# A change to a kernel

A Trainium2 kernel in Tile. Each change is traced through the code before it is run; then its result is given, and at the end why.

## The inputs

From the reference program:

~~~python
D_MODEL = 1024
BATCH = 1
SEQ = 512
DEPTH = 2
CHUNK = 64
MEM_LEN = 256
POOL_GROUPS = 4
POOL_WINDOWS = (2, 4, 8, 16)
POOL_WIDTH = D_MODEL // 2
POOL_GC = POOL_WIDTH // POOL_GROUPS
N_HEADS = 8
HEAD_DIM = 64
ATTN_WIDTH = N_HEADS * HEAD_DIM
IDX_HEADS = 8
IDX_DIM = 64
TOPK_MAX = 256
Q_BLOCK = 128
ATTN_SCALE = HEAD_DIM ** -0.5
IDX_W_SCALE = (IDX_DIM ** -0.5) * (IDX_HEADS ** -0.5)
MEM_HEADS = 4
MEM_HEAD_DIM = 128
MEM_WIDTH = MEM_HEADS * MEM_HEAD_DIM
MEM_SCALE = MEM_HEAD_DIM ** -0.5
N_BRANCH = 3
REL_BUCKETS = 32
REL_MAX_DIST = 1024
EPS = 1e-6
NEG = -1e30
IN_SPLITS = (POOL_WIDTH, POOL_WIDTH,
             ATTN_WIDTH, ATTN_WIDTH, ATTN_WIDTH, ATTN_WIDTH,
             IDX_HEADS * IDX_DIM, IDX_DIM, IDX_HEADS,
             MEM_WIDTH, MEM_WIDTH,
             N_BRANCH * D_MODEL)
IN_COLS = sum(IN_SPLITS)
kernel_name = "hybrid_pool_dsa_mem_gated_trunk"
_drawn_inputs = setup_inputs
def setup_inputs(seed: int = 0) -> dict:
    key = jax.random.key(seed)
    ks = jax.random.split(key, 14)
    f32 = jnp.float32
    nrm = lambda k, shape, scale: jax.random.normal(k, shape, f32) * scale
    return {
        "x": nrm(ks[0], (BATCH, SEQ, D_MODEL), 1.0),
        "mem": nrm(ks[1], (BATCH, MEM_LEN, D_MODEL), 1.0),
        "norm_g": 1.0 + nrm(ks[2], (DEPTH, D_MODEL), 0.02),
        "w_in": nrm(ks[3], (DEPTH, D_MODEL, IN_COLS), D_MODEL ** -0.5),
        "pool_w": nrm(ks[4], (DEPTH, POOL_GROUPS, POOL_GC, POOL_GC), POOL_GC ** -0.5),
        "pool_scale": 1.0 + nrm(ks[5], (DEPTH, POOL_WIDTH), 0.02),
        "mem_norm_g": 1.0 + nrm(ks[6], (DEPTH, D_MODEL), 0.02),
        "w_mem_kv": nrm(ks[7], (DEPTH, D_MODEL, 2 * MEM_WIDTH), D_MODEL ** -0.5),
        "w_branch": nrm(ks[8], (DEPTH, N_BRANCH, POOL_WIDTH, D_MODEL), POOL_WIDTH ** -0.5),
        "w_out": nrm(ks[9], (DEPTH, D_MODEL, D_MODEL), D_MODEL ** -0.5),
        "rel_bias": nrm(ks[10], (REL_BUCKETS, N_HEADS), 0.5),
        "final_g": 1.0 + nrm(ks[11], (D_MODEL,), 0.02),
    }
def setup_inputs(seed=0):
    import zlib
    import numpy as np
    out = dict(_drawn_inputs(seed))
    spreads = {}
    factors = {'norm_g': 3.569, 'pool_scale': 6.372, 'mem_norm_g': 8.0, 'final_g': 2.829}
    for name, (base, spread) in spreads.items():
        noise = np.random.default_rng([zlib.crc32(name.encode()), seed]).standard_normal(out[name].shape)
        drawn = base * np.exp(spread * noise) if base else spread * noise
        out[name] = __import__('jax').numpy.asarray(drawn.astype(out[name].dtype))
    for name, factor in factors.items():
        out[name] = (out[name] * factor).astype(out[name].dtype)
    return out
~~~

## The kernel

This version passes the check below.

~~~python
from contextlib import ExitStack
import numpy as np
import concourse.bass as bass
import concourse.tile as tile
from concourse import mybir
from concourse.masks import make_identity
from concourse._compat import with_exitstack
F32 = mybir.dt.float32
F32R = mybir.dt.float32r
AF = mybir.ActivationFunctionType
ALU = mybir.AluOpType
AX = mybir.AxisListType
PSUM = bass.MemoryType.PSUM
DRAM = bass.MemoryType.DRAM
P = 128
D = 1024
S = 512
M = 256
DEPTH = 2
KT = D // P
H = 8
DH = 64
MH = 4
TOPK = 128
NQ = S // P
EPS = 1e-6
NEG = -1e30
TAKEN = -3e38
ATTN_SCALE = 64 ** -0.5
IDX_W_SCALE = (64 ** -0.5) * (8 ** -0.5)
MEM_SCALE = 128 ** -0.5
NREL = 640
C_PU, C_PZ, C_AQ, C_AK, C_AV, C_AZ = 0, 512, 1024, 1536, 2048, 2560
C_IQ, C_IK, C_MQ, C_MZ, C_G = 3072, 3584, 3656, 4168, 4680
TILED = (("iq", C_IQ, 4), ("mq", C_MQ, 4), ("pu", C_PU, 4), ("aq", C_AQ, 4), ("ak", C_AK, 4),
         ("mz", C_MZ, 4), ("pz", C_PZ, 4), ("az", C_AZ, 4), ("g0", C_G, 8), ("g1", C_G + 1024, 8),
         ("g2", C_G + 2048, 8))
TILE_AT = {}
_n = 0
for _name, _c, _k in TILED:
    TILE_AT[_name] = _n
    _n += _k
N_TILED = _n
G_NORM, G_MEM, G_POOL, G_FINAL = 0, 8, 16, 40
@with_exitstack
def kernel_body(
    ctx: ExitStack,
    tc: tile.TileContext,
    xT: bass.AP,
    memT: bass.AP,
    small: bass.AP,
    w_tiled: bass.AP,
    w_idx: bass.AP,
    w_av: bass.AP,
    w_pool: bass.AP,
    w_mk: bass.AP,
    w_mv: bass.AP,
    w_br: bass.AP,
    w_out: bass.AP,
    rel_bias: bass.AP,
    onehot: bass.AP,
    out: bass.AP,
):
    nc = tc.nc
    V, A, G, T = nc.vector, nc.scalar, nc.gpsimd, nc.tensor
    cpool = ctx.enter_context(tc.tile_pool(name="cpool", bufs=1))
    keep = ctx.enter_context(tc.tile_pool(name="keep", bufs=1))
    wpool = ctx.enter_context(tc.tile_pool(name="wpool", bufs=3))
    work = ctx.enter_context(tc.tile_pool(name="work", bufs=2))
    dram = ctx.enter_context(tc.tile_pool(name="dram", bufs=1, space=DRAM))
    psum = ctx.enter_context(tc.tile_pool(name="psum", bufs=1, space=PSUM))
    count = [0]
    on_pe, on_pool, on_act, on_dve, on_sp = [], [], [], [], []
    def matmul(*a, **kw):
        on_pe[:] = [T.matmul(*a, **kw)]
    def behind_pe():
        return tc.issue_after(on_pe[0].ins)
    def nm(base):
        count[0] += 1
        return f"{base}_{count[0]}"
    N_S2 = 56
    SH1, PUMP1, PUMP2 = 0, 2, 9
    IQ_AT = (2, 3)
    MS = (2, 4, 5)
    def s2(base, dt=F32, shape=(P, S)):
        return work.tile(list(shape), dt, tag="s2", name=nm(base), bufs=N_S2)
    def wide(base):
        return work.tile([P, 1280], F32, tag="wide", name=nm(base), bufs=3)
    def small_tile(base, shape, dt=F32, bufs=6):
        return work.tile(list(shape), dt, tag=base, name=nm(base), bufs=bufs)
    PSUM_BUFS = {"pj": 3, "at": 2, "tr": 2, "pv": 1}
    def bank(tag, shape=(P, S)):
        return psum.tile(list(shape), F32, tag=tag, name=nm(tag), bufs=PSUM_BUFS[tag])
    def pj():
        return bank("pj")
    ident = cpool.tile([P, P], F32, tag="ident", name="ident")
    make_identity(nc, ident)
    ones = cpool.tile([P, 1], F32, tag="ones", name="ones")
    G.memset(ones, 1.0)
    mhalf = cpool.tile([P, 4], F32, tag="mhalf", name="mhalf")
    G.memset(mhalf, -0.5)
    warm = cpool.tile([P, 4], F32, tag="warm", name="warm")
    mask0 = cpool.tile([P, P], F32, tag="mask0", name="mask0")
    G.memset(mask0, 0.0)
    G.memset(mask0[0:64, 64:128], NEG)
    gains = cpool.tile([P, 48], F32, tag="gains", name="gains")
    edge = cpool.tile([P, 4, 16], F32, tag="edge", name="edge")
    for g in range(4):
        w = 2 << g
        for t in range(16):
            G.memset(edge[:, g, t:t + 1], float(np.float32(w) / np.float32(min(t + 1, w))))
    h_hi = [keep.tile([P, S], F32R, tag=f"hh{k}", name=f"hh{k}") for k in range(KT)]
    h_lo = [keep.tile([P, S], F32R, tag=f"hl{k}", name=f"hl{k}") for k in range(KT)]
    mem_row = cpool.tile([P, M], F32, tag="mem_row", name="mem_row")
    mem_col = cpool.tile([P, 4], F32, tag="mem_col", name="mem_col")
    pool_share = [0, 0]
    def sub_lo(out_lo, src, hi):
        pool_share[0] += pool_share[1]
        eng = V
        if pool_share[0] >= 4:
            pool_share[0] -= 4
            eng = G
        eng.tensor_sub(out_lo, src, hi)
    def split(hi, lo, src):
        A.copy(hi, src)
        return V.tensor_sub(lo, src, hi)
    def split_scaled(hi, lo, src, scale):
        on_act[:] = [A.mul(hi, src, scale)]
        return V.scalar_tensor_tensor(lo, src, scale, hi.bitcast(F32), op0=ALU.mult, op1=ALU.subtract)
    def chunk(src, n=1024, eng=None):
        raw = wpool.tile([P, 1024], F32, tag="wraw", name=nm("wraw"), bufs=3)
        nc.sync.dma_start(raw[:, :n], src)
        hi = wpool.tile([P, 1024], F32R, tag="whi", name=nm("whi"), bufs=3)
        lo = wpool.tile([P, 1024], F32R, tag="wlo", name=nm("wlo"), bufs=3)
        A.copy(hi[:, :n], raw[:, :n])
        if eng is None:
            sub_lo(lo[:, :n], raw[:, :n], hi[:, :n])
        else:
            eng.tensor_sub(lo[:, :n], raw[:, :n], hi[:, :n])
        return hi, lo
    def mm3(ps, w_hi, w_lo, r_hi, r_lo, start, stop):
        matmul(ps, w_hi, r_hi, start=start, stop=False)
        matmul(ps, w_hi, r_lo, start=False, stop=False)
        matmul(ps, w_lo, r_hi, start=False, stop=stop)
    def mm3v(ps, t_hi, t_lo, w_hi, w_lo, start, stop):
        matmul(ps, t_hi, w_hi, start=start, stop=False)
        matmul(ps, t_hi, w_lo, start=False, stop=False)
        matmul(ps, t_lo, w_hi, start=False, stop=stop)
    def project(c, r_hi, r_lo, nk=KT, off=0, m=P, c0=0, n=S, out=None):
        hi, lo = c
        ps = pj() if out is None else out
        for k in range(nk):
            a = slice(off + k * m, off + k * m + m)
            mm3(ps[:m, :n], hi[:, a], lo[:, a], r_hi[k][:, c0:c0 + n], r_lo[k][:, c0:c0 + n],
                k == 0, k == nk - 1)
        return ps
    def tiled(l, name, i, c0=0, n=S, out=None):
        return project(chunk(w_tiled[l, TILE_AT[name] + i]), h_hi, h_lo, c0=c0, n=n, out=out)
    def square_sums(col, sq, nb, start, stop):
        for b in range(nb):
            matmul(col[:, b:b + 1], sq[:, b * P:(b + 1) * P], ones, start=start and b == 0, stop=stop,
                     skip_group_check=True)
    def rstd_cols(col, nb, r):
        v = small_tile("rs_v", [P, 4])
        V.tensor_scalar(v[:, :nb], col[:, :nb], 1.0 / D, EPS, op0=ALU.mult, op1=ALU.add)
        on_pool[:] = [G.tensor_tensor(r[:, :nb], v[:, :nb], mhalf[:, :nb], op=ALU.pow)]
    def spread(r, nb):
        pb = bank("at")
        for b in range(nb):
            matmul(pb[:, b * P:(b + 1) * P], r[:, b:b + 1].to_broadcast([P, P]), ident,
                     start=True, stop=True)
        return pb
    def norm_add(sums, k, xk, n=S, apart=KT - 1):
        sq = s2("sq")[:, :n]
        on_act[:] = [A.activation(sq, xk, AF.Square)]
        last = on_act[0]
        if k not in (0, apart):
            last = V.tensor_add(sums[0], sums[0], sq)
        else:
            sums.append(sq)
        return last
    def norm_cols(sums, nb=NQ):
        col = bank("tr")
        for i, sq in enumerate(sums):
            square_sums(col, sq, nb, i == 0, i == len(sums) - 1)
        r = small_tile("rs_r", [P, 4])
        rstd_cols(col, nb, r)
        return r
    def norm_x(l, x, pb):
        for k in range(KT):
            hf = s2("hf")
            g = 20 * l + G_NORM + k
            V.scalar_tensor_tensor(hf, x[k], gains[:, g:g + 1], pb, op0=ALU.mult, op1=ALU.mult)
            A.copy(h_hi[k], hf)
            V.tensor_sub(h_lo[k], hf, h_hi[k])
    def load_mem(ks=range(0, KT, 2)):
        ms = []
        for k in ks:
            t = s2("mem", shape=(P, 2, M))
            on_sp[:] = [nc.sync.dma_start(t, memT[k * P:(k + 2) * P, :].rearrange("(a p) m -> p a m", p=P))]
            ms.append(t)
        return ms
    def mem_parts(l, m, k):
        hi = s2("memh", F32R, (P, 2, M))
        lo = s2("meml", F32R, (P, 2, M))
        for a in range(2):
            g = 20 * l + G_MEM + k + a
            on_dve[:] = [split_scaled(hi[:, a, :], lo[:, a, :], m[:, a, :], gains[:, g:g + 1])]
        return [hi[:, 0, :], hi[:, 1, :]], [lo[:, 0, :], lo[:, 1, :]]
    def mem_k(l, h, mh, ml, c, banks):
        if h % 2 == 0:
            banks.append(pj())
        project(c, mh, ml, n=M, out=banks[-1][:, h % 2 * M:h % 2 * M + M])
    def mem_k_norm(banks):
        fs = []
        for ps in banks:
            fs.append(s2("mkf", shape=(P, 2, M)))
            V.tensor_mul(fs[-1], ps.rearrange("p (a m) -> p a m", a=2),
                         mem_row[:, None, :].to_broadcast([P, 2, M]))
        return fs
    def mem_k_end(fs):
        mk = []
        for f in fs:
            hi = s2("mkh", F32R, (P, 2, M))
            lo = s2("mkl", F32R, (P, 2, M))
            split(hi, lo, f)
            mk += [(hi[:, 0, :], lo[:, 0, :]), (hi[:, 1, :], lo[:, 1, :])]
        return mk
    def mem_v(l, c, b, mh, ml, part, pv):
        hi, lo = part
        for a in range(2):
            k = 2 * c + a
            w = slice(a * 512, a * 512 + 512)
            tk = slice(b * P, b * P + P)
            mm3v(pv[b], mh[k][:, tk], ml[k][:, tk], hi[:, w], lo[:, w], k == 0, k == KT - 1)
    def mem_v_end(pv):
        mv = []
        for b in range(2):
            hi = s2("mvh", F32R)
            lo = s2("mvl", F32R)
            split_scaled(hi, lo, pv[b], mem_col[:, b:b + 1])
            mv.append((hi, lo))
        return mv
    nc.scalar.dma_start(gains, small)
    A.activation(warm, mhalf, AF.Square)
    raw, hi, lo = (wpool.tile([P, 1024], t, tag=g, name=nm(g), bufs=3)
                   for t, g in ((F32, "wraw"), (F32R, "whi"), (F32R, "wlo")))
    mem0, mh, ml = [], [], []
    for i in range(2):
        c = slice(i * 512, (i + 1) * 512)
        mem0 += load_mem((4 * i,))
        nc.sync.dma_start(raw[:, c], w_mk[0, 0, :, c])
        mem0 += load_mem((4 * i + 2,))
        for k in (4 * i, 4 * i + 2):
            a, b = mem_parts(0, mem0[k // 2], k)
            mh += a
            ml += b
            if k == 4 * i:
                A.copy(hi[:, c], raw[:, c])
                V.tensor_sub(lo[:, c], raw[:, c], hi[:, c])
    first = [(hi, lo)]
    with tc.issue_after(on_sp[0].ins), tc.issue_after(on_act[0].ins), tc.issue_after(on_dve[0].ins):
        first += [chunk(w_mk[0, 1], eng=V)]
    sq = []
    for k in range(0, KT, 2):
        sq.append(s2("sq", shape=(P, 2, M)))
        G.tensor_mul(sq[-1], mem0[k // 2], mem0[k // 2])
        if k > 0:
            G.tensor_add(sq[0], sq[0], sq[-1])
    x = [s2("x") for _ in range(KT)]
    def load_x(*ks):
        for k in ks:
            last = nc.sync.dma_start(x[k], xT[k * P:(k + 1) * P, :])
        return tc.issue_after(last.ins)
    sums = []
    with load_x(0, 1):
        first.append(chunk(w_mk[0, 2], eng=V))
        behind = load_x(2, 3, 4)
    for k in range(3):
        norm_add(sums, k, x[k])
    with behind, tc.issue_after(on_act[0].ins):
        first.append(chunk(w_mk[0, 3], eng=V))
        behind = load_x(5, 6, 7)
    for k in range(3, 7):
        last = norm_add(sums, k, x[k])
    norm_add(sums, 7, x[7])
    banks, pv = [], [pj(), bank("pv")]
    mem_k(0, 0, mh, ml, first[0], banks)
    for h in (1, 2):
        with behind_pe():
            mem_k(0, h, mh, ml, first[h], banks)
    with behind_pe():
        col = bank("tr")
        for a in range(2):
            square_sums(col, sq[0][:, a, :], 2, a == 0, a == 1)
    with behind, tc.issue_after(last.ins), tc.issue_after(on_act[0].ins):
        rstd_cols(col, 2, mem_col)
        parts_v = [chunk(w_mv[0, c], eng=V) for c in range(2)]
    with behind_pe():
        mem_k(0, 3, mh, ml, first[3], banks)
    with behind_pe():
        r = norm_cols(sums)
    with behind_pe():
        mem_v(0, 0, 0, mh, ml, parts_v[0], pv)
    with behind_pe():
        pb = spread(r, NQ)
    with behind_pe():
        V.tensor_copy(mem_row, spread(mem_col, 2)[:, :M])
    with behind_pe():
        mem_v(0, 0, 1, mh, ml, parts_v[0], pv)
    mkf = mem_k_norm(banks)
    with tc.issue_after(on_pool[0].ins):
        parts_v += [chunk(w_mv[0, c], eng=G) for c in (2, 3)]
    with behind_pe():
        for c in range(1, 4):
            for b in range(2):
                mem_v(0, c, b, mh, ml, parts_v[c], pv)
    norm_x(0, x, pb)
    mk = mem_k_end(mkf)
    mv = mem_v_end(pv)
    bias_one = dram.tile([H, NREL], F32, name="bias_one")
    bias_row = dram.tile([H, P, NREL], F32, name="bias_row")
    x1 = dram.tile([D, S], F32, name="x1")
    def bias_heads():
        oh = wide("oh")[:32, :NREL]
        br = wide("br")[:H, :NREL]
        rb = small_tile("rb", [32, H], bufs=1)
        nc.sync.dma_start(oh, onehot)
        nc.sync.dma_start(rb, rel_bias)
        for i in range(2):
            c = slice(i * 320, (i + 1) * 320)
            ps = bank("at")
            matmul(ps[:H, :320], rb, oh[:, c], start=True, stop=True)
            A.copy(br[:, c], ps[:H, :320])
        nc.sync.dma_start(bias_one, br)
    def bias_rows():
        for h in range(H):
            nc.sync.dma_start(bias_row[h], bass.AP(tensor=bias_one.tensor, offset=bias_one.offset + h * NREL,
                                                   ap=[[0, P], [1, NREL]]))
    def rel_tile(h):
        e = s2("rel")
        nc.sync.dma_start(e, bass.AP(tensor=bias_row.tensor, offset=bias_row.offset + h * P * NREL + 127,
                                     ap=[[NREL - 1, P], [1, 512]]))
        return e
    background = []
    def pump(n, behind):
        n = min(n, len(background))
        if n:
            with tc.issue_after(behind.ins):
                for _ in range(n):
                    background.pop(0)()
    for l in range(DEPTH):
        pool_share[1] = 1
        ps = project(chunk(w_idx[l], 8 * 72, eng=G), h_hi, h_lo, m=72)
        ik_hi = s2("ikh", F32R)
        ik_lo = s2("ikl", F32R)
        for o in (0, 64):
            A.copy(ik_hi[o:o + 64, :], ps[0:64, :])
            V.tensor_sub(ik_lo[o:o + 64, :], ps[0:64, :], ik_hi[0:64, :])
        iw_row = s2("iwr")
        A.mul(iw_row[0:8, :], ps[64:72, :], IDX_W_SCALE)
        iw = small_tile("iw", [P, 3, 8], bufs=2)
        pt = bank("tr")
        for b in range(3):
            T.transpose(pt[:, b * 8:b * 8 + 8], iw_row[0:8, (b + 1) * P:(b + 2) * P], ident[0:8, 0:8])
        V.tensor_copy(iw.rearrange("p a b -> p (a b)"), pt[:, :24])
        def stack_pair(ps, n, scale=None):
            out2 = []
            for e in range(2):
                t = s2("stk", F32R)
                a, b = slice(64 * e, 64 * e + 64), slice(64 - 64 * e, 128 - 64 * e)
                if scale is None:
                    A.copy(t[a, :n], ps[a, :n])
                    V.tensor_sub(t[b, :n], ps[a, :n], t[a, :n])
                else:
                    A.mul(t[a, :n], ps[a, :n], scale)
                    V.scalar_tensor_tensor(t[b, :n], ps[a, :n], scale, t[a, :n].bitcast(F32),
                                           op0=ALU.mult, op1=ALU.subtract)
                out2.append(t)
            return out2
        iq = []
        for i in range(4):
            iq += stack_pair(tiled(l, "iq", i, c0=P, n=S - P, out=bank("at") if i in IQ_AT else None), S - P)
        vt = []
        pv = [pj(), pj(), pj(), bank("pv")]
        def values(c, i, part):
            hi, lo = part
            b, a = divmod(i, 2)
            k = 2 * c + a
            w = slice(a * 512, a * 512 + 512)
            tk = slice(b * P, b * P + P)
            mm3v(pv[b], h_hi[k][:, tk], h_lo[k][:, tk], hi[:, w], lo[:, w], k == 0, k == KT - 1)
        score = {}
        def index_score(qb, h):
            n = (qb + 1) * P
            if h == 0:
                score[qb] = s2("acc")
            acc = score[qb][:, :n]
            ps = bank("at")
            q = iq[h][:, (qb - 1) * P:qb * P]
            matmul(ps[:, :n], q, ik_hi[:, :n], start=True, stop=False)
            matmul(ps[:, :n], q, ik_lo[:, :n], start=False, stop=True)
            r = s2("relu")
            A.activation(r[:, :n], ps[:, :n], AF.Relu)
            w = iw[:, qb - 1, h:h + 1]
            if h == 0:
                V.tensor_scalar(acc, r[:, :n], w, None, op0=ALU.mult)
            else:
                V.scalar_tensor_tensor(acc, r[:, :n], w, acc, op0=ALU.mult, op1=ALU.add)
            if h == 7:
                G.memset(acc[0:64, n - 64:n], NEG)
        part = chunk(w_av[l, 0])
        for i in range(8):
            values(0, i, part)
        if l == 0:
            bias_heads()
        for qb in range(1, NQ):
            part = chunk(w_av[l, qb])
            for h in range(8):
                index_score(qb, h)
                values(qb, h, part)
        for b in range(NQ):
            t2 = []
            for g in range(2):
                t = s2("v", F32R, (P, 4, P))
                src = pv[b][:, g * 256:(g + 1) * 256].rearrange("p (h d) -> p h d", d=DH)
                A.copy(t[:, :, 0:64], src)
                V.tensor_sub(t[:, :, 64:128], src, t[:, :, 0:64])
                t2.append(t)
            vt.append(t2)
        def topk_round(qb, r):
            n = (qb + 1) * P
            a = score[qb]
            m8 = small_tile("m8", [P, 8])
            V.max(m8, a[:, :n])
            V.match_replace(out=a[:, :n], in_to_replace=m8, in_values=a[:, :n], imm_value=TAKEN)
        def mask_of(qb):
            n = (qb + 1) * P
            a = score[qb]
            V.tensor_scalar(a[:, :n], a[:, :n], TAKEN, NEG, op0=ALU.not_equal, op1=ALU.mult)
            G.memset(a[0:64, n - 64:n], NEG)
        for r in range(TOPK // 8):
            for qb in (1, 2, 3):
                background.append(lambda qb=qb, r=r: topk_round(qb, r))
        for qb in (1, 2, 3):
            background.append(lambda qb=qb: mask_of(qb))
        def to_keys(col_of, kb, qbs, col0, hi, lo):
            pt = bank("tr")
            for i, qb in enumerate(qbs):
                T.transpose(pt[:, i * P:(i + 1) * P], col_of(qb, kb), ident)
            n = len(qbs) * P
            A.copy(hi[:, col0:col0 + n], pt[:, :n])
            V.tensor_sub(lo[:, col0:col0 + n], pt[:, :n], hi[:, col0:col0 + n])
        def parts(base):
            return (work.tile([P, 1408], F32R, tag="pth", name=nm(base + "h"), bufs=2),
                    work.tile([P, 1408], F32R, tag="ptl", name=nm(base + "l"), bufs=2))
        y, yh, yl = {}, {}, {}
        mqs, pms, mps = {}, {}, {}
        def mq_tile(h):
            hi = s2("mqh", F32R)
            lo = s2("mql", F32R)
            mqs[h] = hi, lo
            return split(hi, lo, tiled(l, "mq", h, out=bank("at") if h == 0 else None))
        def mem_soft(h):
            mq_hi, mq_lo = mqs.pop(h)
            st = small_tile("mst", [P, 4, 4], bufs=4)
            pms[h] = []
            for g in range(2):
                ps = bank("at")
                for a in range(2):
                    tk = slice((2 * g + a) * P, (2 * g + a + 1) * P)
                    o = ps[:, a * M:(a + 1) * M]
                    matmul(o, mq_hi[:, tk], mk[h][0], start=True, stop=False)
                    matmul(o, mq_hi[:, tk], mk[h][1], start=False, stop=False)
                    matmul(o, mq_lo[:, tk], mk[h][0], start=False, stop=True)
                V.tensor_reduce(st[:, 0, 2 * g:2 * g + 2], ps.rearrange("p (a m) -> p a m", a=2),
                                op=ALU.max, axis=AX.X)
                V.tensor_scalar(st[:, 1, 2 * g:2 * g + 2], st[:, 0, 2 * g:2 * g + 2], -MEM_SCALE, None,
                                op0=ALU.mult)
                pp = s2("pm")
                for a in range(2):
                    i = 2 * g + a
                    A.activation(pp[:, a * M:(a + 1) * M], ps[:, a * M:(a + 1) * M], AF.Exp,
                                 bias=st[:, 1, i:i + 1], scale=MEM_SCALE, accum_out=st[:, 2, i:i + 1])
                V.reciprocal(st[:, 3, 2 * g:2 * g + 2], st[:, 2, 2 * g:2 * g + 2])
                for a in range(2):
                    i = 2 * g + a
                    V.tensor_scalar(pp[:, a * M:(a + 1) * M], pp[:, a * M:(a + 1) * M],
                                    st[:, 3, i:i + 1], None, op0=ALU.mult)
                    pms[h].append(pp[:, a * M:(a + 1) * M])
        def mem_turn(h):
            pm = pms.pop(h)
            hi, lo = parts("pm")
            for mb in range(2):
                to_keys(lambda qb, kb: pm[qb][:, kb * P:(kb + 1) * P], mb, range(NQ), mb * S, hi, lo)
            mps[h] = hi, lo
        def mem_mix(h):
            hi, lo = mps.pop(h)
            ps = bank("pv")
            for mb in range(2):
                w = slice(h * P, h * P + P)
                c = slice(mb * S, mb * S + S)
                mm3(ps, mv[mb][0][:, w], mv[mb][1][:, w], hi[:, c], lo[:, c], mb == 0, mb == 1)
            t = s2("ym")
            A.copy(t, ps)
            y["m", h] = t
        pw = s2("pw", shape=(P, 4, P))
        nc.sync.dma_start(pw, w_pool[l].rearrange("p (g d) -> p g d", g=4))
        pw_hi = s2("pwh", F32R, (P, 4, P))
        pw_lo = s2("pwl", F32R, (P, 4, P))
        A.copy(pw_hi, pw)
        G.tensor_sub(pw_lo, pw, pw_hi)
        pools, pls = {}, {}
        def pool_tile(g):
            ps = tiled(l, "pu", g)
            u = wide("pu")
            G.memset(u[:, 0:16], 0.0)
            A.copy(u[:, 16:16 + S], ps)
            uw = s2("uw")
            A.mul(uw, ps, float(2 << g))
            cur = u
            step = 1
            for i in range(g + 1):
                nxt = wide("ps")
                if i < g:
                    G.memset(nxt[:, 0:16], 0.0)
                G.tensor_add(nxt[:, 16:16 + S], cur[:, 16:16 + S], cur[:, 16 - step:16 + S - step])
                cur = nxt
                step *= 2
            G.tensor_mul(cur[:, 16:32], cur[:, 16:32], edge[:, g, :])
            d = s2("pd")
            G.tensor_sub(d, cur[:, 16:16 + S], uw)
            pools[g] = d
        def pool_split(g):
            hi = s2("plh", F32R)
            lo = s2("pll", F32R)
            pls[g] = hi, lo
            split_scaled(hi, lo, pools.pop(g), 1.0 / (2 << g))
        def pool_mix(g):
            hi, lo = pls.pop(g)
            ps = bank("pv")
            mm3(ps, pw_hi[:, g, :], pw_lo[:, g, :], hi, lo, True, True)
            t = s2("yp")
            A.mul(t, ps, gains[:, 20 * l + G_POOL + g:20 * l + G_POOL + g + 1])
            y["p", g] = t
        def z_tile(b, i):
            ps = tiled(l, b + "z", i)
            t = s2("z")
            A.activation(t, ps, AF.Tanh, scale=0.5)
            V.scalar_tensor_tensor(t, t, 1.0, ps, op0=ALU.add, op1=ALU.mult)
            V.tensor_mul(t, t, y.pop((b, i)))
            yh[b, i] = s2("yh", F32R)
            yl[b, i] = s2("yl", F32R)
            return split_scaled(yh[b, i], yl[b, i], t, 0.5)
        acc, gate = {}, {}
        mg_hi, mg_lo = {}, {}
        def gate_tile(bi, j):
            ps = tiled(l, f"g{bi}", j)
            s = s2("sg")
            A.activation(s, ps, AF.Tanh, scale=0.5)
            gate[bi, j] = s
        def branch_tile(bi, jp):
            b = "pam"[bi]
            c = chunk(w_br[l, bi, jp])
            for a in range(2):
                j = 2 * jp + a
                s = gate.pop((bi, j))
                ps = project(c, [yh[b, i] for i in range(4)], [yl[b, i] for i in range(4)], nk=4, off=a * 512)
                last = V.scalar_tensor_tensor(s, s, 1.0, ps, op0=ALU.add, op1=ALU.mult)
                if j not in acc:
                    acc[j] = s
                else:
                    G.tensor_add(acc[j], acc[j], s)
            return last
        def merge(j):
            mg_hi[j] = s2("mgh", F32R)
            mg_lo[j] = s2("mgl", F32R)
            split_scaled(mg_hi[j], mg_lo[j], acc[j], 0.5)
        def branch_units(bi):
            out = []
            for jp in range(4):
                out += [lambda j=2 * jp + a: gate_tile(bi, j) for a in range(2)]
                out.append(lambda jp=jp: branch_tile(bi, jp))
            return out
        qs, khs, kls = {}, {}, {}
        def q_pair(i):
            qs[2 * i], qs[2 * i + 1] = stack_pair(tiled(l, "aq", i), S, ATTN_SCALE)
        def k_pair(i):
            ps = tiled(l, "ak", i)
            for e in range(2):
                kh = s2("kh", F32R)
                kl = s2("kl", F32R)
                a, b = slice(64 * e, 64 * e + 64), slice(64 - 64 * e, 128 - 64 * e)
                A.copy(kh[a, :], ps[a, :])
                A.copy(kh[b, :], ps[a, :])
                V.tensor_sub(kl[a, :], ps[a, :], kh[a, :])
                V.tensor_sub(kl[b, :], ps[a, :], kh[a, :])
                khs[2 * i + e], kls[2 * i + e] = kh, kl
        probs, pts = {}, {}
        Q_COL = (0, 128, 384, 768)
        def bias_of(h):
            rel = rel_tile(h)
            p = wide("p")
            for qb in range(NQ):
                n = (qb + 1) * P
                mb = mask0 if qb == 0 else score[qb]
                G.tensor_add(p[:, Q_COL[qb]:Q_COL[qb] + n], rel[:, 512 - n:512], mb[:, :n])
            probs[h] = p
        def soft(h, qbs):
            p = probs[h]
            st = small_tile("ast", [P, 3, 4], bufs=6)
            for qb in qbs:
                n = (qb + 1) * P
                nn = max(n, 256)
                ps = bank("at")
                q = qs[h][:, qb * P:(qb + 1) * P]
                matmul(ps[:, :nn], q, khs[h][:, :nn], start=True, stop=False)
                matmul(ps[:, :nn], q, kls[h][:, :nn], start=False, stop=True)
                pq = p[:, Q_COL[qb]:Q_COL[qb] + n]
                V.tensor_tensor_reduce(out=pq, in0=ps[:, :n], in1=pq, op0=ALU.add, op1=ALU.min,
                                       scale=-1.0, scalar=3e38, accum_out=st[:, 0, qb:qb + 1])
                A.activation(pq, pq, AF.Exp, bias=st[:, 0, qb:qb + 1], scale=-1.0,
                             accum_out=st[:, 1, qb:qb + 1])
                V.reciprocal(st[:, 2, qb:qb + 1], st[:, 1, qb:qb + 1])
                V.tensor_scalar(pq, pq, st[:, 2, qb:qb + 1], None, op0=ALU.mult)
        KEY_COL = (0, 512, 896, 1152)
        def turn(h, kbs):
            p = probs[h]
            if h not in pts:
                pts[h] = parts("pt")
                for t in pts[h]:
                    G.memset(t[:, 1152:1280].bitcast(F32), 0.0)
            hi, lo = pts[h]
            def col_of(qb, kb):
                c = Q_COL[qb] + kb * P
                return p[:, c:c + P]
            for kb in kbs:
                to_keys(col_of, kb, range(kb, NQ), (0, 512, 896, 1280)[kb], hi, lo)
        def mix(h):
            hi, lo = pts.pop(h)
            ps = bank("pv")
            e = h % 2
            for kb in range(NQ):
                q0 = min(kb, 2) * P
                w = vt[kb][h // 4][:, h % 4, :]
                for part in (hi, lo):
                    matmul(ps[:, q0:S], w, part[:, KEY_COL[kb]:KEY_COL[kb] + S - q0],
                             start=kb == 0 and part is hi, stop=kb == NQ - 1 and part is lo)
            if e == 0:
                y["a", h // 2] = s2("ya")
            t = s2("yt")
            a, b = slice(64 * e, 64 * e + 64), slice(64 - 64 * e, 128 - 64 * e)
            A.copy(t[a, :], ps[b, :])
            V.tensor_add(y["a", h // 2][a, :], ps[a, :], t[a, :])
        pool_share[1] = SH1
        units, after = [], {}
        for i in range(4):
            units += [lambda i=i: mq_tile(i), lambda i=i: pool_tile(3 - i)]
            for n, f in ((MS[0], lambda i=i: mem_soft(i)), (MS[1], lambda i=i: mem_turn(i)), (MS[2], lambda i=i: mem_mix(i)),
                         (4, lambda i=i: pool_split(3 - i)), (6, lambda i=i: pool_mix(3 - i))):
                after.setdefault(2 * i + n, []).append(f)
        units += [lambda b=b, i=i: z_tile(b, 3 - i if b == "p" else i) for b in "mp" for i in range(4)]
        for n, u in enumerate(units):
            for f in after.get(n, ()):
                f()
            last = u()
            if last:
                pump(PUMP1, last)
        if l == 0:
            bias_rows()
        for f in branch_units(0):
            last = f()
            if last:
                pump(PUMP2, last)
        q_pair(0)
        k_pair(0)
        while background:
            background.pop(0)()
        bias_of(0)
        pool_share[1] = 0
        fill = branch_units(2)
        def filler(i, pair):
            if i % 2 == 0 and i < 6:
                pair(i // 2 + 1)
            elif fill:
                fill.pop(0)()
        for i in range(H + 1):
            if i < H:
                soft(i, (0, 1))
                if i + 1 < H:
                    bias_of(i + 1)
            filler(i, q_pair)
            if i < H:
                soft(i, (2, 3))
            if i > 1:
                mix(i - 2)
            if i > 0:
                turn(i - 1, (0, 1))
            filler(i, k_pair)
            if i > 0:
                turn(i - 1, (2, 3))
        filler(H + 1, None)
        mix(H - 1)
        while fill:
            fill.pop(0)()
        for i in range(4):
            z_tile("a", i)
        if l + 1 < DEPTH:
            mh, ml = [], []
            for i, m in enumerate(load_mem()):
                a, b = mem_parts(l + 1, m, 2 * i)
                mh += a
                ml += b
        for jp in range(4):
            for a in range(2):
                gate_tile(1, 2 * jp + a)
            branch_tile(1, jp)
            for a in range(2):
                merge(2 * jp + a)
        x = []
        sums, first = [], []
        src = xT if l == 0 else x1
        for j in range(KT):
            x.append(s2("x"))
            nc.sync.dma_start(x[j], src[j * P:(j + 1) * P, :])
        mg = [mg_hi[k] for k in range(KT)], [mg_lo[k] for k in range(KT)]
        if l + 1 < DEPTH:
            for j in range(KT):
                ps = project(chunk(w_out[l, j]), *mg)
                V.tensor_add(x[j], x[j], ps)
                nc.scalar.dma_start(x1[j * P:(j + 1) * P, :], x[j])
                norm_add(sums, j, x[j], apart=None)
            banks = []
            mem_k(l + 1, 0, mh, ml, chunk(w_mk[l + 1, 0], eng=G), banks)
            c1, c2 = (chunk(w_mk[l + 1, h], eng=G) for h in (1, 2))
            with behind_pe():
                r = norm_cols(sums)
            with behind_pe():
                mem_k(l + 1, 1, mh, ml, c1, banks)
            with behind_pe():
                pb = spread(r, NQ)
            norm_x(l + 1, x, pb)
            mem_k(l + 1, 2, mh, ml, c2, banks)
            mem_k(l + 1, 3, mh, ml, chunk(w_mk[l + 1, 3], eng=G), banks)
            mk = mem_k_end(mem_k_norm(banks))
            pv = [pj(), bank("pv")]
            for c in range(4):
                part = chunk(w_mv[l + 1, c], eng=G)
                for b in range(2):
                    mem_v(l + 1, c, b, mh, ml, part, pv)
            mv = mem_v_end(pv)
    sums = {0: [], 1: []}
    def last_tile(j, c, halves):
        c0, n = halves[0] * 256, len(halves) * 256
        ps = project(c, *mg, c0=c0, n=n)
        xj = x[j][:, c0:c0 + n]
        V.tensor_add(xj, xj, ps[:, :n])
        for i in halves:
            norm_add(sums[i], counts[i], x[j][:, i * 256:i * 256 + 256], 256)
            counts[i] += 1
        A.mul(xj, xj, gains[:, G_FINAL + j:G_FINAL + j + 1])
    def finish(half, r):
        c = slice(half * 256, half * 256 + 256)
        pb = spread(r, 2)
        if half == 0:
            pbs = s2("pbs")
            A.copy(pbs[:, :256], pb[:, :256])
        for k in (0, 2, 6, 4):
            o = s2("o", shape=(P, 2, 256))
            for a in range(2):
                if k == 6 and half == 0:
                    G.tensor_mul(o[:, a, :], x[k + a][:, c], pbs[:, :256])
                else:
                    V.tensor_mul(o[:, a, :], x[k + a][:, c], pb[:, :256])
            nc.sync.dma_start(out[k * P:(k + 2) * P, c].rearrange("(a p) t -> p a t", p=P), o)
    counts = [0, 0]
    for j in range(KT - 3):
        last_tile(j, chunk(w_out[l, j]), (0, 1))
    tail = [(j, chunk(w_out[l, j])) for j in range(KT - 3, KT)]
    for j, c in tail:
        last_tile(j, c, (0,))
    last_tile(*tail[2], (1,))
    r = norm_cols(sums[0], 2)
    last_tile(*tail[1], (1,))
    finish(0, r)
    last_tile(*tail[0], (1,))
    finish(1, norm_cols(sums[1], 2))
def _bucket_onehot():
    rel = np.arange(NREL) - 511
    n = np.abs(rel)
    large = 8 + (np.log(np.maximum(n, 1).astype(np.float32) / np.float32(8)) / np.float32(np.log(128.0))
                 * np.float32(8)).astype(np.int32)
    b = np.where(rel > 0, 16, 0) + np.where(n < 8, n, np.minimum(large, 15))
    return (np.arange(32)[:, None] == b[None, :]).astype(np.float32)
def kernel(x, mem, norm_g, w_in, pool_w, pool_scale, mem_norm_g, w_mem_kv, w_branch, w_out, rel_bias,
           final_g):
    import concourse.bacc as bacc
    from concourse.bass_utils import run_bass_kernel_spmd
    def arr(a):
        return np.ascontiguousarray(np.asarray(a))
    x, mem, norm_g, w_in, pool_w, pool_scale, mem_norm_g, w_mem_kv, w_branch, w_out, rel_bias, final_g = (
        np.asarray(a) for a in (x, mem, norm_g, w_in, pool_w, pool_scale, mem_norm_g, w_mem_kv, w_branch,
                                w_out, rel_bias, final_g))
    L = DEPTH
    def cols(w, c, n, k):
        t = w[:, :, c:c + n * P].reshape(L, k, P, n, P).transpose(0, 3, 2, 1, 4)
        return t.reshape(L, n, P, k * P)
    def rows(w):
        return w.reshape(L, 4, 2, P, 512).transpose(0, 1, 3, 2, 4).reshape(L, 4, P, 1024)
    def per_part(g):
        return g.reshape(-1, P).T
    arrays = {
        "xT": arr(x[0].T),
        "memT": arr(mem[0].T),
        "small": arr(np.concatenate(
            [per_part(g) for l in range(L) for g in (norm_g[l], mem_norm_g[l], pool_scale[l])]
            + [per_part(final_g)], axis=1)),
        "w_tiled": arr(np.concatenate([cols(w_in, c, n, KT) for _, c, n in TILED], axis=1)),
        "w_idx": arr(w_in[:, :, C_IK:C_IK + 72].reshape(L, KT, P, 72).transpose(0, 2, 1, 3).reshape(L, P, KT * 72)),
        "w_av": arr(rows(w_in[:, :, C_AV:C_AV + 512])),
        "w_pool": arr(pool_w.transpose(0, 2, 1, 3).reshape(L, P, 512)),
        "w_mk": arr(cols(w_mem_kv, 0, 4, KT)),
        "w_mv": arr(rows(w_mem_kv[:, :, 512:])),
        "w_br": arr(w_branch.reshape(L, 3, 4, P, 4, 2, P).transpose(0, 1, 4, 3, 5, 2, 6).reshape(L, 3, 4, P, 1024)),
        "w_out": arr(cols(w_out, 0, 8, KT)),
        "rel_bias": arr(rel_bias),
        "onehot": _bucket_onehot(),
    }
    nc = bacc.Bacc("TRN2", target_bir_lowering=False, num_devices=1, dynamic_dma_scratch_size=1024)
    args = [nc.dram_tensor(f"in_{n}", a.shape, mybir.dt.from_np(a.dtype), kind="ExternalInput").ap()
            for n, a in arrays.items()]
    out = nc.dram_tensor("out_T", (D, S), F32, kind="ExternalOutput").ap()
    with tile.TileContext(nc) as tc:
        kernel_body(tc, *args, out)
    r = run_bass_kernel_spmd(nc, [{f"in_{n}": a for n, a in arrays.items()}], core_ids=[0])
    return np.ascontiguousarray(r.results[0]["out_T"].T)[None]
~~~

## The check

Each version is built for the chip and then run in the instruction-level simulator with its race detector on. The run must end, and the outputs must be finite and agree with the reference within bounds. A version can fail by a data race, a semaphore race, a deadlock, NaN or inf, wrong values, a read of memory that it has not written, or a refusal by the build. The simulator fills memory that was never written with NaN and refuses most reads of bytes that still belong to an earlier tile. Tile gives a tile its slot at its first write; tiles of one tag take their slots in the order in which the code first writes them, while other ready work may be reordered; a deadlock over slots is found when the kernel is built.

## Change 1, to the kernel above

~~~diff
--- before.py
+++ after.py
@@ -78,7 +78,7 @@
     def nm(base):
         count[0] += 1
         return f"{base}_{count[0]}"
-    N_S2 = 56
+    N_S2 = 30
     SH1, PUMP1, PUMP2 = 0, 2, 9
     IQ_AT = (2, 3)
     MS = (2, 4, 5)
~~~

### Trace

1. The diff has one hunk: `N_S2 = 56` becomes `N_S2 = 30`. It is the `bufs` value for tag `s2` in pool `work`, so the 2 KiB-per-partition ring goes from 56 slots to 30. No shape, index, PSUM bank, engine or explicit semaphore changes, and SBUF use shrinks.

2. The slot rule: a tile takes a slot at its first write, in code order within the tag, and gives it back after its last accessor. Question: does any `s2` first write find 30 live tiles whose last readers all depend on that write or on later ones?

3. Prologue. `mem_parts` leaves 4 `memh` and 4 `meml` (8 tiles). `mem0` is 4, `sq` 4, `x` 8: 24 in all. The `mem0` and `sq` tiles go once the squares are summed, apart from `sq[0]`, which waits for `square_sums`. Later come 2 `sums` tiles, 2 `mkf`, the `hf` temporaries, 4 `mk` and 4 `mv`, while `x` drains in `norm_x`. Program order stays within 30, so nothing is stuck here.

4. Index phase, layer 0. `mk` 4, `mv` 4, `ik` 2, `iq` 8 and `score` 3 make 21, with `relu` temporaries above that. The 8 `vt` tiles are written after the index scores, when `iq` and `ik` can go. Fits.

5. Units loop. Base after `vt`: mk 4 + mv 4 + score 3 + vt 8 + `pwh`/`pwl` 2 = 21. At n=0, `mqh`/`mql` give 23; n=1 adds `uw` and `pd`, 25. By n=5, heads 0 and 1 of `mk` have been read, so 2 of its tiles are free: 19 + pd 1 + pl 2 + pm 2 + mq 2 + ym 1 = 27, and `uw` with `pd` makes 29.

6. At n=7: 19 base + ym0, ym1, yp3 (3) + pd 1 + pl 2 + pm 2 + mq 2 = 29. `uw` is the 30th and `d = s2("pd")` the 31st, while `G.tensor_sub(d, ..., uw)` still reads `uw`. Question: is this already a cycle? Not necessarily: `pool_mix(2)`'s matmuls read `plh`/`pll` into a `pv` bank without any new `s2` tile, and `mem_turn(2)` likewise reads `pm` into `tr` and `pth`/`ptl`. Reordered ahead, either frees slots. A tight place, left open.

7. Z phase. Each `z_tile` consumes one `y` and keeps `yh` and `yl`; `t` is temporary. At its end `mk`, `mv`, `pw` and the `y` tiles are dead. Live: score 3 (read by `bias_of` for every head), vt 8 (read until `mix`), and `yh`/`yl` for "m" and "p", 16. Total 27.

8. `branch_units(0)` runs two `gate_tile` calls, then one `branch_tile`, four times. `s = s2("sg")` becomes `acc[j] = s`, and `acc[j]` is read until `merge(j)`, near the layer's end. So gates 0, 1 and 2 take slots 28, 29 and 30. Gate 3 needs a 31st; all eight would need 35.

9. Can reordered work free a slot for gate 3? `score` is read by `bias_of(7)`, which first needs `rel_tile`'s `s2("rel")`, later in tag order. `vt` needs `mix(7)`, behind those. `yh["m"]` needs `branch_units(2)`, whose gates are later `s2` tiles. `acc` 0..2 need `merge`, with new `mgh`/`mgl` tiles.

10. The remaining holder is the 8 `yh`/`yl` tiles of "p", freed after the last `project` of `branch_tile(0, 3)`. Those matmuls need no `s2` tile, only `pj` banks. The `pj` order is gate 2, gate 3, branch 2, branch 3, gate 4, and so on, with 3 banks. Gate 3's bank is held until its `AF.Tanh` writes the missing slot; branch 2 can finish. Branch 3 holds a bank because its `scalar_tensor_tensor` needs gate 3's `s`; gate 4 holds the third because its tanh needs a still later `s2`. All three banks are stuck, so branch 7's projection never starts and "p" is never released. The cycle closes.

11. Other fault kinds: no operand moves, Tile generates the ordering for slot reuse, and smaller SBUF cannot run out of space. The n=7 squeeze is only possible; the layer 0 gate cycle holds under any permitted order. Forecast: a deadlock over `s2` slots, found when the kernel is built.

Verdict before the run: it deadlocks (chance of passing: 3 in 100).

### Result

The version deadlocked.

~~~text
DeadlockException: Deadlock detected!
Tile ptl_597_3076 (needed by I-3078, InstMemset from kernel.py::632) is waiting for a slot of tag 'ptl' of pool 'work' (bufs=2); all of that tag's slots are held by ptl_540_2776, ptl_568_2922.
Tile pth_596_3075 (needed by I-3077, InstMemset from kernel.py::632) is waiting for a slot of tag 'pth' of pool 'work' (bufs=2); all of that tag's slots are held by pth_539_2775, pth_567_2921.
Tile sg_437_2214 (needed by I-2215, InstActivation from kernel.py::560) is waiting for a slot of tag 's2' of pool 'work' (bufs=30); all of that tag's slots are held by acc_134_781, acc_154_861, acc_174_941, sg_408_2054, sg_413_2087, sg_432_2181, v_191_1015, v_192_1018, v_193_1021, v_194_1024, v_195_1027, v_196_1030, v_197_1033, v_198_1036, yh_323_1640, yh_334_1694, yh_351_1765, yh_362_1819, yh_373_1870, yh_382_1915, yh_391_1960, yh_400_2005, yl_324_1641, yl_335_1695, yl_352_1766, yl_363_1820, yl_374_1871, yl_383_1916, yl_392_1961, yl_401_2006.
Tile pj_460_2316 (needed by I-2317, InstMatmult from kernel.py::75) is waiting for a slot of tag 'pj' of pool 'psum' (bufs=3); all of that tag's slots are held by pj_436_2189, pj_442_2236, pj_455_2283.
Tile whi_479_2436 (needed by I-2438, InstTensorCopy from kernel.py::135) is waiting for a slot of tag 'whi' of pool 'wpool' (bufs=3); all of that tag's slots are held by whi_458_2312, whi_463_2345, whi_474_2403.
Tile wraw_494_2538 (needed by I-2539, InstDMACopy from kernel.py::132) is waiting for a slot of tag 'wraw' of pool 'wpool' (bufs=3); all of that tag's slots are held by wraw_478_2434, wraw_483_2467, wraw_488_2501.
If the tiles on a line above must be live at the same time, raise bufs= for their tag or give some of them another tag.
  line 833, in kernel: with tile.TileContext(nc) as tc:
~~~

## Trying a fix

Steps 8 to 10 found it: `sg_437_2214` is gate 3, and the 30 holders are three score `acc` tiles, three `sg`, eight `v`, sixteen `yh`/`yl`. `N_S2 = 30` set it off; the attention loop's program-order peak of 40 needs covering too.

~~~diff
--- before.py
+++ after.py
@@ -79,5 +79,5 @@
         count[0] += 1
         return f"{base}_{count[0]}"
-    N_S2 = 30
+    N_S2 = 44
     SH1, PUMP1, PUMP2 = 0, 2, 9
     IQ_AT = (2, 3)
~~~

Gates peak at 35. Inside the attention loop, 27 held tiles (3 score, 8 `v`, 8 `yh`/`yl`, 8 `acc`) gain 9 for three heads, 2 `sg`, 2 `ya`: 40 at `i = 5`. With 44 slots code order always fits, so first writes in that order cannot close a cycle. The ring stays 12 slots below 56, and space is no risk. A miscount above four tiles is the remaining risk, which looks small. Chance of passing: 93 in 100.

The patched version passed the check.

The run confirms that 44 slots build and pass, though not on a chip. It does not show that 40 would do: the count of 40 and the four spare slots were not tested apart. The patch cures the fault and adds no ordering. It gives up 14 of the 26 slots that the change saved. Giving `sg` in `gate_tile` its own tag may be another place to mend; it was not tried, and the tiles left in `s2` would have to be counted again.

## Why change 1 failed

The rule: a tag needs enough slots for every tile that must be live before the work that frees one can run. That a slot is taken at first write, in tag order, is the check's statement; that it is freed after the last accessor is how Tile releases a tile. Before the change, 56 slots exceeded the largest live count in code order, so a gate's wait for a slot or a bank could always end.

On a chip. The build stops while the instructions are being ordered, so no program exists and nothing reaches a chip.

The trace in hindsight. One detail of step 9 is false: the four `vt` tiles of heads 0 to 3 are last read by `mix(3)`, not `mix(7)`. `mix(3)` also stands behind later `s2` tiles, so the step's conclusion holds. In step 10, "only `pj` banks" leaves out the weight tiles that `chunk` writes. The message shows `whi_479_2436` and `wraw_494_2538` waiting too, behind chunks whose projections wait for the same banks, so the cycle is the one told. Steps 7, 8 and, apart from that detail, 10 decided it, and the message bears them out. The recount of step 6 also stands, and the result settles its open doubt: the `yh_`, `yl_` and `sg_` tiles among the holders are first written after n=7, so the n=7 squeeze did not stop the build. The patched version, with 44 slots against the 31 counted there, does not have that squeeze.

To carry over. When a change lowers the `bufs` of a tag shared by many tiles, count the tiles live in each phase. Where the count exceeds the new number, check whether the work that would free one needs a later tile of that tag, or a slot of another tag held by a stalled instruction.
